# A change to a kernel

A Trainium2 kernel in Tile. Each change is traced through the code before it is run; then its result is given, and at the end why.

## The reference

~~~python
import numpy as np
def setup_inputs():
    batch, seq_len, in_dim, out_dim = 16, 2048, 256, 256
    rank = 16
    return {
        "x": np.random.randn(batch, seq_len, in_dim).astype(np.float32),
        "W": np.random.randn(in_dim, out_dim).astype(np.float32) * 0.02,
        "lora_A": np.random.randn(in_dim, rank).astype(np.float32) * 0.02,
        "lora_B": np.random.randn(rank, out_dim).astype(np.float32) * 0.02,
        "lora_E": np.random.randn(rank).astype(np.float32),
        "scale": np.float32(1.0),
    }
def reference(x: np.ndarray, W: np.ndarray, lora_A: np.ndarray, lora_B: np.ndarray,
              lora_E: np.ndarray, scale: float) -> np.ndarray:
    batch, seq_len, in_dim = x.shape
    out_dim = W.shape[1]
    x_flat = x.reshape(-1, in_dim)
    y = x_flat @ W
    lora_out = x_flat @ lora_A
    lora_out = lora_out * lora_E
    lora_out = lora_out @ lora_B
    y = y + scale * lora_out
    return y.reshape(batch, seq_len, out_dim).astype(np.float32)
import numpy as _np_drawn
_drawn = setup_inputs
def setup_inputs():
    _np_drawn.random.seed(8457646)
    return _drawn()
~~~

## The kernel

This version passes the check below.

~~~python
import concourse.bass as bass
import concourse.tile as tile
from concourse import mybir
PLAN = [48, 32, 48, 32, 48, 48]
PIECES = {0: [24, 24], 2: [24, 24]}
SLOTS = [48, 48, 48, 32]
LEAD = 4
AFTER = {1: [4, 5]}
HOLD, IDLE = 0, 7
ISSUE_LOAD, ISSUE_STORE = {5: 20}, {3: 30}
S, G = 8, 4
P = 128
FP32 = mybir.dt.float32
BF16 = mybir.dt.bfloat16
class Count:
    def __init__(self, nc, name):
        self.sem = nc.alloc_semaphore(name)
        self.total = 0
    def by(self, ins, n=1):
        self.total += n
        ins.then_inc(self.sem, n)
        return self.total
def kernel_body(tc, x, W, lora_A, lora_B, lora_E, scale, out):
    nc = tc.nc
    x_flat = x.flatten_outer_dims()
    out_flat = out.flatten_outer_dims()
    N, K = x_flat.shape
    M = out_flat.shape[1]
    R = lora_B.shape[0]
    KC = K // P
    assert K == M and sum(PLAN) * P == N
    starts = [sum(PLAN[:i]) * P for i in range(len(PLAN))]
    steps = [(i, r) for i, b in enumerate(PLAN) for r in range(0, b, S)]
    NS = len(steps)
    assert NS % 2 == 0
    def rows_of(flat, i):
        b, r0 = PLAN[i], starts[i]
        return flat[r0:r0 + b * P, :].rearrange("(p b) k -> p b k", b=b)
    def sbuf(name, shape, dt):
        return nc.alloc_sbuf_tensor(name, shape, dt).ap()
    def psum(name, shape, dt):
        return nc.alloc_psum_tensor(name, shape, dt).ap()
    slots = [sbuf(f"xy{s}", [P, rows, K], FP32) for s, rows in enumerate(SLOTS)]
    a_sb = sbuf("a_sb", [P, KC, R], FP32)
    e_sb = sbuf("e_sb", [R, 1], FP32)
    w_sb = sbuf("w_sb", [P, KC, M], FP32)
    b_sb = sbuf("b_sb", [R, M], FP32)
    b_bf = sbuf("b_bf", [R, M], BF16)
    ate = sbuf("ate", [R, KC, P], BF16)
    weff = sbuf("weff", [P, KC, M], BF16)
    ident = sbuf("ident", [P, P], FP32)
    xb = [sbuf(f"xb{k}", [P, S, K], BF16) for k in range(2)]
    words = [t[:, :, :].rearrange("p s k -> p (s k)").bitcast(FP32).rearrange("p (s w) -> p s w", s=S) for t in xb]
    xt = [sbuf(f"xt{k}", [P, S, P], FP32) for k in range(2)]
    pairs = [t[:, :, :].rearrange("p s t -> p (s t)").bitcast(BF16).rearrange("p (s t c) -> p s t c", s=S, c=KC) for t in xt]
    ps_xt = [psum(f"psum_xt{k}", [P, S, P], FP32) for k in range(2)]
    ps_y = [psum(f"psum_y{k}", [P, G, M], FP32) for k in range(2)]
    ps_at = ps_xt[1][:R, :KC, :]
    ps_aeb = ps_xt[1][:, S // 2:, :].rearrange("p s t -> p (s t)").rearrange("p (c m) -> p c m", c=KC)
    s_w, s_a, s_b, s_e = (Count(nc, f"s_{k}") for k in "wabe")
    pieces = {}
    for i, b in enumerate(PLAN):
        parts = PIECES.get(i, [b])
        pieces[i] = [(sum(parts[:j]), n) for j, n in enumerate(parts)]
    s_ld = {(i, r): Count(nc, f"s_ld{i}_{r}") for i in pieces for r, n in pieces[i]}
    s_st = [Count(nc, f"s_st{i}") for i in range(len(PLAN))]
    s_id, s_set, s_v, s_t, s_m, s_y = (
        Count(nc, k) for k in ("s_id", "s_set", "s_v", "s_t", "s_m", "s_y"))
    go = nc.alloc_semaphore("go")
    can_m = nc.alloc_semaphore("can_m")
    can_t = [nc.alloc_semaphore(f"can_t{k}") for k in range(2)]
    can_y = [[nc.alloc_semaphore(f"can_y{h}_{k}") for k in range(2)] for h in range(S // G)]
    def slot(i):
        return slots[i % LEAD][:, :PLAN[i], :]
    opening = []
    def transfer(queue, count, **aps):
        ins = queue.dma_start(**aps)
        for names in opening:
            names.add(ins.ins.name)
        count.by(ins, 16)
    def load(i):
        for r, n in pieces[i]:
            transfer(nc.sync, s_ld[i, r], out=slot(i)[:, r:r + n, :], in_=rows_of(x_flat, i)[:, r:r + n, :])
    def store(i):
        transfer(nc.sync, s_st[i], out=rows_of(out_flat, i), in_=slot(i))
    def spent(engine, count):
        engine.wait_ge(count.sem, count.total).then_inc(count.sem, -count.total)
    def take(sem):
        nc.tensor.wait_ge(sem, 1).then_inc(sem, -1)
    opening.append(tc.info.no_tile_sem_insts)
    transfer(nc.sync, s_w, out=w_sb, in_=W.rearrange("(p c) m -> p c m", c=KC))
    transfer(nc.scalar, s_a, out=a_sb, in_=lora_A.rearrange("(p c) r -> p c r", c=KC))
    transfer(nc.scalar, s_b, out=b_sb, in_=lora_B)
    transfer(nc.scalar, s_e, out=e_sb, in_=lora_E[:, None])
    for i in range(LEAD):
        load(i)
    opening.clear()
    tc.close()
    tc.compile()
    s_id.by(nc.gpsimd.memset(ident, 0.0))
    nc.gpsimd.wait_ge(s_id.sem, 1)
    s_id.by(nc.gpsimd.affine_select(
        out=ident, in_=ident, compare_op=mybir.AluOpType.not_equal, fill=1.0, base=0,
        pattern=[[-1, P]], channel_multiplier=1))
    def rounded(t):
        i, r = steps[t]
        if (i, r) in s_ld:
            nc.vector.wait_ge(s_ld[i, r].sem, 16)
        if t == NS // 2 + 2:
            for _ in range(10):
                nc.vector.engine_nop()
            nc.vector.wait_ge(s_st[HOLD].sem, 16)
            nc.vector.sem_inc(go, 1)
        nc.vector.tensor_copy(out=xb[t % 2], in_=slot(i)[:, r:r + S, :]).then_inc(can_t[t % 2], 1)
    def copied(t):
        nc.vector.wait_ge(s_t.sem, t + 1)
        nc.vector.tensor_copy(out=xt[t % 2], in_=ps_xt[t % 2]).then_inc(can_m, 1)
    nc.vector.wait_ge(s_b.sem, 16)
    s_v.by(nc.vector.tensor_copy(out=b_bf, in_=b_sb))
    nc.tensor.wait_ge(s_a.sem, 16)
    nc.tensor.wait_ge(s_id.sem, 2)
    for c in range(KC):
        at_done = nc.tensor.transpose(ps_at[:, c, :], a_sb[:, c, :], ident)
    s_set.by(at_done)
    nc.vector.wait_ge(s_e.sem, 16)
    nc.vector.wait_ge(s_set.sem, 1)
    s_v.by(nc.vector.tensor_scalar(
        out=ate, in0=ps_at, scalar1=e_sb, scalar2=float(scale),
        op0=mybir.AluOpType.mult, op1=mybir.AluOpType.mult))
    nc.tensor.wait_ge(s_v.sem, 2)
    for c in range(KC):
        aeb_done = nc.tensor.matmul(ps_aeb[:, c, :], ate[:, c, :], b_bf, start=True, stop=True)
    s_set.by(aeb_done)
    nc.vector.wait_ge(s_w.sem, 16)
    nc.vector.wait_ge(s_set.sem, 2)
    s_v.by(nc.vector.tensor_add(out=weff, in0=w_sb, in1=ps_aeb))
    rounded(0)
    rounded(1)
    for t in range(NS):
        copied(t)
        if t + 2 < NS:
            rounded(t + 2)
    nc.vector.sem_inc(can_t[NS % 2], 1)
    nc.vector.sem_inc(go, 1)
    def transposed(k):
        nc.tensor.wait_ge(can_t[k], 1)
        for j in range(S):
            done = nc.tensor.transpose(ps_xt[k][:, j, :], words[k][:, j, :], ident)
            if j == 1:
                done.then_inc(can_t[k], -1)
        done.then_inc(s_t.sem, 1)
    def multiplied(k):
        take(can_m)
        for h in range(S // G):
            nc.tensor.wait_ge(can_y[h][k], 1)
            for j in range(G):
                for c in range(KC):
                    done = nc.tensor.matmul(
                        ps_y[h][:, j, :], pairs[k][:, h * G + j, :, c], weff[:, c, :],
                        start=(c == 0), stop=(c == KC - 1))
                if j == 0:
                    done.then_inc(can_y[h][k], -1)
            done.then_inc(s_m.sem, 1)
    transposed(0)
    nc.tensor.wait_ge(s_v.sem, 3)
    wide = w_sb[:, :, :].rearrange("p c m -> p (c m)")
    with nc.tensor.Fori(0, 2):
        with nc.tensor.Fori(0, NS // 4):
            for k in range(2):
                transposed(1 - k)
                multiplied(k)
        take(go)
        nc.tensor.wait_ge(can_y[0][0], 1)
        for _ in range(IDLE):
            nc.tensor.matmul(ps_y[0][:, :2, :].rearrange("p g m -> p (g m)"), ident, wide, start=True, stop=True)
    s_t.total, s_m.total = NS + 1, NS * S // G
    for h in range(S // G):
        nc.scalar.sem_inc(can_y[h][0], 1)
    n = 0
    for i, r in [(i, r + g) for i, r in steps for g in range(0, S, G)]:
        n += 1
        nc.scalar.wait_ge(s_m.sem, n)
        t, h = divmod(n - 1, S // G)
        y = nc.scalar.copy(out=slot(i)[:, r:r + G, :], in_=ps_y[h])
        free = can_y[h][(t + 1) % 2]
        if r + G < PLAN[i]:
            y.then_inc(free, 1)
        else:
            done = s_y.by(y)
            if n < s_m.total:
                nc.scalar.wait_ge(s_y.sem, done)
                nc.scalar.sem_inc(free, 1)
            nc.sync.wait_ge(s_y.sem, done)
            if i in ISSUE_STORE:
                nc.sync.wait_ge(s_t.sem, ISSUE_STORE[i])
            store(i)
            for later in AFTER.get(i, []):
                nc.sync.wait_ge(s_st[later - LEAD].sem, 16)
                if later in ISSUE_LOAD:
                    nc.sync.wait_ge(s_t.sem, ISSUE_LOAD[later])
                load(later)
    for count in [s_a, s_id]:
        spent(nc.tensor, count)
    spent(nc.tensor, s_v)
    for count in [s_b, s_e, s_w, s_set] + list(s_ld.values()):
        spent(nc.vector, count)
    spent(nc.scalar, s_m)
    nc.tensor.wait_ge(can_y[0][NS % 2], 1).then_inc(can_y[0][NS % 2], -1)
    for count in [s_y, s_t] + s_st:
        spent(nc.sync, count)
_INS = ['x', 'W', 'lora_A', 'lora_B', 'lora_E', 'scale']
_OUTS = [((16, 2048, 256), 'float32')]
_NUMBERS = {'scale': 1.0}
def kernel(**inputs):
    import numpy as _np
    import concourse.bacc as _bacc
    import concourse.tile as _tile
    from concourse import mybir as _mybir
    from concourse.bass_utils import run_bass_kernel_spmd as _run
    nc = _bacc.Bacc("TRN2", target_bir_lowering=False, num_devices=1)
    arrays, args = {}, []
    for name in _INS:
        if name in _NUMBERS:
            args.append(_NUMBERS[name])
            continue
        a = _np.ascontiguousarray(inputs[name])
        if a.dtype.kind in "iu":
            a = a.astype(_np.int64)
        arrays[f"in_{name}_dram"] = a
        args.append(nc.dram_tensor(f"in_{name}_dram", a.shape, _mybir.dt.from_np(a.dtype), kind="ExternalInput").ap())
    for i, (shape, dtype) in enumerate(_OUTS):
        dt = _mybir.dt.from_np(_np.dtype(dtype))
        args.append(nc.dram_tensor(f"out_{i}_dram", shape, dt, kind="ExternalOutput").ap())
    with _tile.TileContext(nc) as tc:
        kernel_body(tc, *args)
    r = _run(nc, [arrays], core_ids=[0])
    got = tuple(r.results[0][f"out_{i}_dram"] for i in range(len(_OUTS)))
    return got[0]
~~~

## The check

Each version is built for the chip and then run in the instruction-level simulator with its race detector on. The run must end, and the outputs must be finite and agree with the reference within bounds. A version can fail by a data race, a semaphore race, a deadlock, NaN or inf, wrong values, a read of memory that it has not written, or a refusal by the build. The simulator fills memory that was never written with NaN and refuses most reads of bytes that still belong to an earlier tile. Tile gives a tile its slot at its first write; tiles of one tag take their slots in the order in which the code first writes them, while other ready work may be reordered; a deadlock over slots is found when the kernel is built. The race detector takes semaphore waits and drains, with what follows from them, as order. Queue order serves between TensorE's matmuls and transposes, except in the row-tile case below; on another engine it does not order a compute instruction's write after an earlier compute instruction's read, whatever the distance. It also counts as data races, when nothing orders them, two engines on one PSUM bank and 32-partition quadrant, reads included; two matmuls from different row tiles of one tiling mode into one bank and quadrant; and two Pool instructions in which different Q7 cores both read or both write the same 16 partitions, the cores being counted from each operand's start partition. A wait on an engine's compute instruction covers its earlier compute instructions. Most reads of SBUF or PSUM bytes last written under another tensor's name are refused, padding included.

## Change 1, to the kernel above

~~~diff
--- before.py
+++ after.py
@@ -1,13 +1,13 @@
 import concourse.bass as bass
 import concourse.tile as tile
 from concourse import mybir
-PLAN = [48, 32, 48, 32, 48, 48]
-PIECES = {0: [24, 24], 2: [24, 24]}
-SLOTS = [48, 48, 48, 32]
-LEAD = 4
-AFTER = {1: [4, 5]}
-HOLD, IDLE = 0, 7
-ISSUE_LOAD, ISSUE_STORE = {5: 20}, {3: 30}
+PLAN = [56, 56, 48, 48, 48]
+PIECES = {0: [16, 16, 24], 1: [16, 16, 24], 2: [24, 24], 3: [24, 24], 4: [24, 24]}
+SLOTS = [56, 56, 48]
+LEAD = 3
+AFTER = {1: [3, 4]}
+HOLD, SPEND, IDLE = 0, 4, 5
+ISSUE_LOAD, ISSUE_STORE = {4: 20}, {3: 29}
 S, G = 8, 4
 P = 128
 FP32 = mybir.dt.float32
@@ -48,6 +48,7 @@
     b_bf = sbuf("b_bf", [R, M], BF16)
     ate = sbuf("ate", [R, KC, P], BF16)
     weff = sbuf("weff", [P, KC, M], BF16)
+    spare = sbuf("spare", [P, 2 * S, K], BF16)
     ident = sbuf("ident", [P, P], FP32)
     xb = [sbuf(f"xb{k}", [P, S, K], BF16) for k in range(2)]
     words = [t[:, :, :].rearrange("p s k -> p (s k)").bitcast(FP32).rearrange("p (s w) -> p s w", s=S) for t in xb]
@@ -92,11 +93,12 @@
     transfer(nc.scalar, s_a, out=a_sb, in_=lora_A.rearrange("(p c) r -> p c r", c=KC))
     transfer(nc.scalar, s_b, out=b_sb, in_=lora_B)
     transfer(nc.scalar, s_e, out=e_sb, in_=lora_E[:, None])
-    for i in range(LEAD):
-        load(i)
+    load(0)
     opening.clear()
     tc.close()
     tc.compile()
+    for i in range(1, LEAD):
+        load(i)
     s_id.by(nc.gpsimd.memset(ident, 0.0))
     nc.gpsimd.wait_ge(s_id.sem, 1)
     s_id.by(nc.gpsimd.affine_select(
@@ -110,6 +112,8 @@
             for _ in range(10):
                 nc.vector.engine_nop()
             nc.vector.wait_ge(s_st[HOLD].sem, 16)
+            for _ in range(SPEND):
+                nc.vector.tensor_copy(out=spare, in_=slot(i)[:, r:r + 2 * S, :])
             nc.vector.sem_inc(go, 1)
         nc.vector.tensor_copy(out=xb[t % 2], in_=slot(i)[:, r:r + S, :]).then_inc(can_t[t % 2], 1)
     def copied(t):
~~~

### Trace

1. The hunks in order.
 - Constants: `PLAN` becomes five tiles of 56, 56, 48, 48, 48 rows. There are new `PIECES`, three slots of 56, 56, 48 rows, `LEAD = 3`, `AFTER = {1: [3, 4]}`, `SPEND = 4`, `IDLE = 5` and new issue thresholds on `s_t`.
 - Buffers: a new SBUF tensor `spare`, [128, 16, 256] BF16.
 - Opening: only `load(0)` stays before `tc.close()`. Loads 1 and 2 move after `tc.compile()`, on the sync queue.
 - `rounded`: at t == NS // 2 + 2, four Vector copies from `slot(i)` into `spare`, between the wait on `s_st[HOLD]` and `sem_inc(go, 1)`.

2. Shapes. The plan sums to 256, and 256 × 128 = 32768 = N, so the assert holds. Steps per tile are 7, 7, 6, 6, 6, so NS = 32, even, and NS // 4 = 8 as before. Tile 3 uses slot 0 (48 of 56 rows) and tile 4 uses slot 1. The slots take 160 KiB per partition against 176 KiB before; `spare` adds 8 KiB. Space shrinks.

3. Does every piece have a step that waits on it? Tiles 0 and 1 have pieces at rows 0, 16, 32; tiles 2 to 4 at rows 0, 24. All are multiples of 8, so `if (i, r) in s_ld` meets every one. A step is 8 rows and no piece boundary falls inside a step. Each piece has its own semaphore, reaching 16 once. Closed.

4. Moved loads. `opening` only records names for Tile's bookkeeping, and it is empty when loads 1 and 2 are issued, as it is for the late `load(later)`. Their targets, slots 1 and 2, have no earlier accessor. The first readers are `rounded(7)` and `rounded(14)`, behind `wait_ge(s_ld[i, r].sem, 16)`. On the sync queue they precede every `s_y` wait. Nothing waits for them earlier.

5. Slot reuse. After store 1, sync runs `wait_ge(s_st[0].sem, 16)` and then load 3 into slot 0; then `wait_ge(s_st[1].sem, 16)`, `wait_ge(s_t.sem, 20)` and load 4 into slot 1. Each old store has landed. Vector's reads of the old tile precede the matmuls whose `s_m` released Scalar's copies, and those led to `s_y`. No reload touches slot 2. Closed by the `s_st` waits.

6. Can the thresholds deadlock? `s_t` = 20 means transposed(19), the last step of tile 2 (steps 14 to 19), which was loaded early. Tile 3 is loaded before this wait. `s_t` = 29, awaited before store 3, means transposed(28) in tile 4 (steps 26 to 31); load 4 is already issued by then. Scalar does not wait on sync, so y copies continue. No cycle appears.

7. The hold. t = 18 is tile 2, r = 32. Vector has done copied(16), so TensorE has issued transposed(16); its first outer trip ends with multiplied(15) and then `take(go)`. Vector waits on store 0, whose `s_y` wait is met at n = 14, long before. Store 0 precedes every `s_t` threshold on sync. Then go rises. The second `sem_inc(go, 1)` follows copied(31), which needs `s_t` = 32, after the first take. Closed.

8. Tails. Scalar's increments of `can_y` follow t + 1. For step 15, h = 0, the free goes to `can_y[0][0]`, which the idle block awaits without spending. At step 31, h = 0 (44 < 48) leaves 1, spent at the end; the last y increments no `can_y`. Tile ends always fall at h = 1, because 56 and 48 are multiples of 8. Five idle matmuls instead of seven write 512 FP32, one bank, in TensorE queue order.

9. Reads of the new copies: `slot(i)[:, r:r + 2 * S, :]` is rows 32:48 of tile 2, exactly to the end of the 48-row slot. Piece (2, 24) covers rows 24:48 and was awaited at t = 17, so the bytes are present. Scalar overwrites rows 32:40 only after rounded(18) has led to multiplied(18), and rows 40:48 after multiplied(19). Both follow these reads through `can_t`, `s_t`, `can_m` and `s_m`, and a wait on a Vector compute instruction covers its earlier compute instructions. Shapes agree at [128, 16, 256], and FP32 to BF16 SBUF copying is legal on Vector.

10. Writes of the new copies. All four run `tensor_copy(out=spare, ...)` over the same 8 KiB per partition, back to back, carrying no increment and with no wait or drain between them. Is there an order between write 1 and write 2? The check counts waits and drains as order, and lets queue order serve between TensorE's matmuls and transposes, except in the row-tile case; these are Vector. The Trainium skill, on VectorE's DRAIN, says it is a start-to-start gap and not a data-visibility fence, and that a same-engine read after write without a semaphore can be stale. It does not say what holds for two writes. The kernel elsewhere separates consecutive Pool accesses to one buffer: `s_id.by(nc.gpsimd.memset(ident, 0.0))` is followed by a wait before `affine_select`. Other Vector rewrites, such as `xb[t % 2]`, have the `s_t` wait of `copied` between them.

11. Could something else order these writes? The ten `engine_nop` and the `s_st` wait come before the first copy only. `sem_inc(go, 1)` comes after the last. `spare` has no reader, so a pair of writes out of order would not alter the output; the complaint would be the race detector's alone. The check's wording singles out a write after a read as unordered by the queue, so an in-order pair of Vector writes may be tolerated. That is the open point.

12. Weighing. Plan, slots, moved loads, thresholds and semaphore totals all close, and no value is changed. The one access with no printed order is the fourfold overwrite of `spare` at t = 18, met on every schedule. With waits and drains as the order on Vector, a write-write data race is the likelier outcome; a pass remains possible if queue order covers two Vector writes.

Verdict before the run: it fails with a data race (chance of passing: 40 in 100).

### Result

The version failed with a data race.

~~~text
RaceCondition: Single-core race (core 0)
WRITE(spare) without proper synchronization with prior op WRITE(spare) which is DVE instruction #49, but this WRITE is only synchronized with DVE instructions through #35.
Prior Instruction I-186 : DVE TensorCopy wait:S[s_st0]>=16 out=[dt.bfloat16@spare_set:[[4096, 128], [1, 4096]]] in=[dt.float32@xy2_set+8192:[[12288, 128], [1, 4096]]] 
Current Instruction I-187 : DVE TensorCopy out=[dt.bfloat16@spare_set:[[4096, 128], [1, 4096]]] in=[dt.float32@xy2_set+8192:[[12288, 128], [1, 4096]]] 
~~~

## Trying a fix

Step 10 found this fault. I-186 and I-187 are the first two of the four `spare` copies: I-187 needs DVE #49, but is ordered only through #35. Waiting on each copy's own count orders all four; four separate buffers would cost 24 KiB more per partition.

~~~diff
--- before.py
+++ after.py
@@ -68,4 +68,5 @@
     s_id, s_set, s_v, s_t, s_m, s_y = (
         Count(nc, k) for k in ("s_id", "s_set", "s_v", "s_t", "s_m", "s_y"))
+    s_spare = Count(nc, "s_spare")
     go = nc.alloc_semaphore("go")
     can_m = nc.alloc_semaphore("can_m")
@@ -114,5 +115,6 @@
             nc.vector.wait_ge(s_st[HOLD].sem, 16)
             for _ in range(SPEND):
-                nc.vector.tensor_copy(out=spare, in_=slot(i)[:, r:r + 2 * S, :])
+                done = s_spare.by(nc.vector.tensor_copy(out=spare, in_=slot(i)[:, r:r + 2 * S, :]))
+                nc.vector.wait_ge(s_spare.sem, done)
             nc.vector.sem_inc(go, 1)
         nc.vector.tensor_copy(out=xb[t % 2], in_=slot(i)[:, r:r + S, :]).then_inc(can_t[t % 2], 1)
@@ -207,5 +209,5 @@
         spent(nc.tensor, count)
     spent(nc.tensor, s_v)
-    for count in [s_b, s_e, s_w, s_set] + list(s_ld.values()):
+    for count in [s_b, s_e, s_w, s_set, s_spare] + list(s_ld.values()):
         spent(nc.vector, count)
     spent(nc.scalar, s_m)
~~~

Each copy raises `s_spare` and Vector waits for that value before the next write, so the four writes are ordered. Only Vector raises, awaits and spends the count: 1 to 4, then back to 0. No wait depends on another engine, so no new deadlock arises, and SBUF use is unchanged. The remaining risk is a fault that this early message hid, in the new plan, the moved loads or the idle block. Chance of passing: 86 in 100.

The patched version passed the check.

The run confirms that a wait on `s_spare` after each copy closes the race and that the count is spent cleanly; the patched version was not run on a chip. The patch cures the fault with a real completion order. The wait after the fourth is more than the writes of `spare` need: it holds `sem_inc(go, 1)` until that copy completes.

## Why change 1 failed

The message gives the deciding rule: a Vector write over an earlier Vector write needs synchronization with it, and queue order does not supply it. Before the change `spare` did not exist, and waits separated Vector's repeated writes to its other buffers.

The code shows no harm to a chip's output: all four copies write identical bytes from an unchanged source, and nothing reads `spare`.

The trace in hindsight. The verdict before the run was right. Step 10 decided it: it found the four writes of `spare` "carrying no increment and with no wait or drain between them". Step 11 placed the earlier wait and the later `sem_inc` correctly and saw that the output could not change. Its doubt, that "an in-order pair of Vector writes may be tolerated", is settled: the detector does not take Vector queue order between two overlapping writes. That doubt was a guess about the checker. The patched version keeps the plan, loads and thresholds that steps 2 to 9 cleared.

To carry over. When a change adds repeated Vector writes to the same bytes, check that each is ordered after the one before it by a drain or by a wait on its completion, directly or through other engines' waits, even if nothing reads the tensor; this checker did not accept Vector queue order between them.
